# A change to a kernel

A Trainium2 kernel in raw Bass for eight cores. Each change is traced through the code before it is run; then its result is given, and at the end why.

## The inputs

From the reference program:

~~~python
D_MODEL = 1024
BATCH = 4
SEQ = 8192
DEPTH = 1
MEM_LEN = 256
BRANCH_WIDTH = D_MODEL // 2
POOL_WINDOWS = (2, 4, 8, 16)
POOL_GROUPS = len(POOL_WINDOWS)
POOL_GROUP_DIM = BRANCH_WIDTH // POOL_GROUPS
DIFF_HEADS = 8
DIFF_QK_DIM = D_MODEL // 32
DIFF_V_DIM = 2 * DIFF_QK_DIM
DIFF_QK_WIDTH = DIFF_HEADS * 2 * DIFF_QK_DIM
MEM_HEADS = 4
MEM_HEAD_DIM = BRANCH_WIDTH // MEM_HEADS
N_BRANCH = 3
Q_BLOCK = 128
LN_EPS = 1e-5
RMS_EPS = 1e-5
DEEPNORM_ALPHA = (2.0 * DEPTH) ** 0.25
DEEPNORM_BETA = (8.0 * DEPTH) ** -0.25
IN_WIDTHS = (BRANCH_WIDTH, BRANCH_WIDTH,
             DIFF_QK_WIDTH, DIFF_QK_WIDTH,
             BRANCH_WIDTH, BRANCH_WIDTH,
             BRANCH_WIDTH, BRANCH_WIDTH,
             N_BRANCH * D_MODEL)
IN_TOTAL = sum(IN_WIDTHS)
def setup_inputs(seed: int = 0) -> dict:
    key = jax.random.key(seed)
    ks = jax.random.split(key, 20)
    f32 = jnp.float32
    d = D_MODEL
    beta = DEEPNORM_BETA
    seg_scale = (beta, 1.0, 1.0, 1.0, beta, 1.0, 1.0, 1.0, 1.0)
    col_scale = jnp.concatenate([jnp.full((wdt,), sc, f32) for wdt, sc in zip(IN_WIDTHS, seg_scale)])
    w_in = jax.random.normal(ks[2], (DEPTH, d, IN_TOTAL), f32) * (d ** -0.5) * col_scale
    kv_scale = jnp.concatenate([jnp.ones((BRANCH_WIDTH,), f32), jnp.full((BRANCH_WIDTH,), beta, f32)])
    w_mem_kv = jax.random.normal(ks[3], (DEPTH, d, 2 * BRANCH_WIDTH), f32) * (d ** -0.5) * kv_scale
    return {
        "x": jax.random.normal(ks[0], (BATCH, SEQ, d), f32),
        "mem": jax.random.normal(ks[1], (BATCH, MEM_LEN, d), f32),
        "ln_in_g": 1.0 + 0.02 * jax.random.normal(ks[4], (d,), f32),
        "ln_in_b": 0.02 * jax.random.normal(ks[5], (d,), f32),
        "w_in": w_in,
        "b_gate": 0.01 * jax.random.normal(ks[6], (DEPTH, N_BRANCH * d), f32),
        "pool_w": jax.random.normal(ks[7], (DEPTH, POOL_GROUPS, POOL_GROUP_DIM, POOL_GROUP_DIM), f32) * (POOL_GROUP_DIM ** -0.5),
        "pool_scale": 1.0 + 0.02 * jax.random.normal(ks[8], (DEPTH, BRANCH_WIDTH), f32),
        "lambda_q1": 0.1 * jax.random.normal(ks[9], (DEPTH, DIFF_QK_DIM), f32),
        "lambda_k1": 0.1 * jax.random.normal(ks[10], (DEPTH, DIFF_QK_DIM), f32),
        "lambda_q2": 0.1 * jax.random.normal(ks[11], (DEPTH, DIFF_QK_DIM), f32),
        "lambda_k2": 0.1 * jax.random.normal(ks[12], (DEPTH, DIFF_QK_DIM), f32),
        "diff_norm_g": 1.0 + 0.02 * jax.random.normal(ks[13], (DEPTH, DIFF_V_DIM), f32),
        "w_mem_kv": w_mem_kv,
        "w_branch": jax.random.normal(ks[14], (DEPTH, N_BRANCH, BRANCH_WIDTH, d), f32) * (BRANCH_WIDTH ** -0.5) * beta,
        "w_out": jax.random.normal(ks[15], (DEPTH, d, d), f32) * (d ** -0.5) * beta,
        "ln_out_g": 1.0 + 0.02 * jax.random.normal(ks[16], (DEPTH, d), f32),
        "ln_out_b": 0.02 * jax.random.normal(ks[17], (DEPTH, d), f32),
    }
~~~

## The kernel

This version passes the check below. Parts that the changes do not touch are left out, as marked.

~~~python
import collections
import contextlib
import numpy as np
import concourse.bass as bass
import concourse.mybir as mybir
from concourse.bass_utils import run_bass_kernel_spmd
F32 = mybir.dt.float32
BF16 = mybir.dt.bfloat16
AF = mybir.ActivationFunctionType
ALU = mybir.AluOpType
AXX = mybir.AxisListType.X
D = 1024
SEQ = 8192
BATCH = 4
NCORES = 8
CH = 512
NSLOT = 8
HALO = 16
OWN = ([0, 3, 4, 7, 8, 11, 12, 15], [1, 2, 5, 6, 9, 10, 13, 14])
ALPHA = 2.0 ** 0.25
LAM_INIT = 0.8 - 0.6 * 1.0
LN_EPS = 1e-5
RMS_EPS = 1e-5
NEG_BIG = -30000.0
SLOPES = [2.0 ** (-(h + 1)) for h in range(8)]
SKIP_THRESH = 144.0
SLOTS = range(NSLOT)
LAST = NSLOT - 1
NORDER = (0, 2, 1)
GROUP = {"u": 0, "pz": 1, "q": 2, "k": 3, "v": 4, "dz": 5, "mq": 6, "mz": 7}
BLOCKS = ([("k", i) for i in range(4)] + [("q", i) for i in range(4)] + [("mk", i) for i in range(4)]
          + [(kind, i) for kind in ("dz", "mq", "mz", "u", "pz") for i in range(4)]
          + [("g", dt_, n) for dt_ in range(8) for n in NORDER])
BLOCKNO = {key: i for i, key in enumerate(BLOCKS)}
class Tally:
    def __init__(self, step=1):
        self.step = step
        self.at = {}
        self.n = 0
        self.counted = False
    def mark(self, key):
        self.n += self.step
        if self.counted:
            assert self.at[key] == self.n, key
        else:
            assert key not in self.at, key
            self.at[key] = self.n
    def __getitem__(self, key):
        return self.at[key] if self.counted else 1
class Dry:
    def wait_ge(self, *a, **k):
        return self
# ... lines 53 to 55 left out
def live(st_, si, kt, h, diag, j):
    if diag:
        return True
    for r in range(2):
        cq = OWN[r][j]
        kc = (OWN[r] if st_ == "own" else OWN[1 - r])[si]
        if kc > cq:
            continue
        if SLOPES[h] * (512 * (cq - kc) - 128 * kt - 127) <= SKIP_THRESH:
            return True
    return False
Step = collections.namedtuple("Step", "no j h ei store si pair diag halves first last load use begins")
def tile_of(s, half):
    return 2 * s.pair + half
def low(s, half):
    return 128 * tile_of(s, half) if s.diag else 0
# ... lines 72 to 96 left out
def lead_memory(j):
    out = []
    for i in range(4):
        out.append(("mq", j, i))
        if i:
            out += [("mo", j, i - 1), ("msum", j, i - 1)]
        out += [("z", "mz", j, i), ("ms", j, i, 0), ("ms", j, i, 1)]
    return out + [("mo", j, 3), ("msum", j, 3)]
def lead_merge(s):
    keys = [(s, dt_, n) for dt_ in range(8) for n in NORDER]
    out = [("g",) + keys[0]]
    for k, key in enumerate(keys):
        if k + 1 < len(keys):
            out.append(("g",) + keys[k + 1])
        out.append(("y",) + key)
    return out
def lead_outs(s):
    return [("out", s, tt, hf) for tt in range(4) for hf in range(2)]
def lead_pool(j):
    out = [("u", j, 0), ("u", j, 1)]
    for g in range(4):
        out.append(("z", "pz", j, g))
        if g:
            out.append(("pmap", j, g - 1))
        if 0 < g < 3:
            out.append(("u", j, g + 1))
    return out + [("pmap", j, 3)]
def lead_ln(s, order):
    tiles = [(st, tt) for st in order for tt in range(4)]
    out = [("ln1", s) + tiles[0], ("ln1", s) + tiles[1], ("ln3", s) + tiles[0]]
    for n, tile in enumerate(tiles):
        if n + 2 < 8:
            out.append(("ln1", s) + tiles[n + 2])
        if n + 1 < 8:
            out.append(("ln3", s) + tiles[n + 1])
        out.append(("T", s) + tile)
    return out
def lead_kv(s, st):
    return [("k", s, st, hp) for hp in range(4)] + [("v", s, st, tt) for tt in range(4)]
def braid(a, b):
    out, i, k = [], 0, 0
    while i < len(a) or k < len(b):
        if k >= len(b) or (i < len(a) and i * len(b) <= k * len(a)):
            out.append(a[i])
            i += 1
        else:
            out.append(b[k])
            k += 1
    return out
def lead(s):
    ln = lead_ln(s, ("oth", "own"))
    a, b = ln.index(("T", s, "oth", 3)) + 1, ln.index(("T", s, "own", 0))
    return ln[:a] + braid(lead_kv(s, "oth"), ln[a:b]) + ln[b:] + lead_kv(s, "own")
def tail(s):
    out = braid(lead_memory(s), lead_pool(s))
    if s == 0:
        out = ([("uh", 0, g) for g in range(4)] + [("mk", hd) for hd in range(4)] + [("mv", 0), ("mv", 1)]) + out
    if s < LAST:
        out += lead_merge(s) + lead_outs(s)
    return out
def plan_periods(n):
    tails = collections.deque(item for s in SLOTS for item in tail(s))
    leads = {}
    for j in SLOTS:
        early = [("q", j, 3)]
        if j == 0:
            early += [("ln1", 0, "halo", 0), ("ln3", 0, "halo", 0), ("T", 0, "halo", 0)]
        leads[j] = (early, collections.deque([("z", "dz", j, i) for i in range(4)] + (lead(j + 1) if j < LAST else [])),
                    [("q", j + 1, hp) for hp in range(3)] if j < LAST else [])
    total = sum(whole(item) for j in SLOTS for part in leads[j] for item in part) + sum(whole(item) for item in tails)
    rate = total / sum(n)
    spent, outs, vs = 0, 0, 0
    periods = []
    for j in SLOTS:
        early, todo, late = leads[j]
        out = list(early)
        spent += sum(whole(item) for item in out) + sum(whole(item) for item in todo) + sum(whole(item) for item in late)
        budget = max(0, rate * sum(n[:j + 1]) - spent)
        full = sum(pace(item) for item in todo)
        mine, given, since = 0, 0, 2
        while todo or (tails and (given < budget or j == LAST)):
            may_lead = (bool(todo) and not (todo[0][0] == "v" and outs % 8)
                        and not (todo[0][0] == "z" and j and (
                            since < 2 or (out[-1][0] == "g" and j) or (todo[0][3] == 3 and given < 40))))
            may_tail = bool(tails) and not (tails[0][0] == "out" and vs % 4)
            want_tail = not todo or (given < budget and given * full <= mine * budget)
            if may_tail and ((want_tail and not (may_lead and todo[0][0] == "z")) or not may_lead):
                item = tails.popleft()
                given += whole(item)
                outs += item[0] == "out"
                since += 1
            else:
                item = todo.popleft()
                mine += pace(item)
                vs += item[0] == "v"
                since = 0 if item[0] == "z" else since
            out.append(item)
        spent += given
        periods.append(out + late)
    return periods
WEIGHT = {"ms": 3, "mo": 2, "msum": 2, "y": 4, "uh": 3, "pmap": 2, "T": 4, "mb": 4, "pre": 4}
HALVED = ("k", "v", "q", "mq", "u", "z", "g", "out", "mk", "mv")
def weight(item):
    return 4 if item[0] in HALVED else WEIGHT.get(item[0], 0)
def whole(item):
    return 8 if item[0] in HALVED else 6 if item[0] == "msum" else weight(item)
def pace(item):
    return {"ln1": 2, "ln3": 4}.get(item[0], whole(item))
def follow(leads):
    out, due = [], []
    def settle(at):
        for d in [d for d in due if d[0] <= at]:
            out.append(d[1])
            due.remove(d)
    for i, item in enumerate(leads + [None] * 8):
        settle(i)
        if item is None:
            settle(i + 0.5)
            continue
        kind, rest = item[0], item[1:]
        if kind in HALVED:
            out.append(("pre", item))
        settle(i + 0.5)
        out.append(item)
        if kind == "z":
            due += [(i + 1.5, ("z2",) + rest), (i + 2.5, ("z3",) + rest)]
        elif kind == "g":
            due += [(i + 1.5, ("g2",) + rest)]
        elif kind == "msum":
            due += [(i + 2, ("mb",) + rest)]
        elif kind == "u":
            due += [(i + 1, ("win",) + rest), (i + 3, ("pl",) + rest)]
        elif kind == "out" and rest[2] == 1:
            due += [(i + 1, ("fin1",) + rest[:2]), (i + 3, ("fin3",) + rest[:2])]
        due.sort(key=lambda d: d[0])
    return out
def prologue_leads():
    ln = lead_ln(0, ("own", "oth"))
    own = lead_kv(0, "own") + [("q", 0, hp) for hp in range(3)]
    return ln[:15] + braid(own, ln[15:]) + lead_kv(0, "oth")
def plan_order(steps):
    order = follow(prologue_leads())
    end_prologue = len(order)
    prev, chain = None, []
    def values():
        order.append(("V", prev))
        for c in chain:
            c[0] -= 1
        while chain and chain[0][0] <= 0:
            order.append(chain.pop(0)[1])
        if prev.last:
            if prev.h % 2 == 0:
                order.extend(c[1] for c in chain)
                chain.clear()
            order.append(("E0", prev.j, prev.h))
            if prev.h % 2:
                a = (prev.j, prev.h // 2)
                chain.extend([n, (kind,) + a] for n, kind in
                             ((1, "E1"), (3, "E2"), (4, "E2b"), (6, "E3"), (8, "E4"), (10, "E5")))
    periods = plan_periods([len(steps[j]) for j in SLOTS])
    for j in SLOTS:
        todo = collections.deque(follow(periods[j]))
# ... lines 259 to 261 left out
        def other(upto, whole=False):
            nonlocal done, inside, opened
            while todo and (done < total * upto / n or (whole and inside)):
                item = todo.popleft()
                order.append(item)
                done += weight(item)
                inside = item[0] == "pre" or (inside and item != opened)
                if item[0] == "pre":
                    opened = item[1]
# ... lines 271 to 283 left out
    for item in follow(lead_merge(LAST) + lead_outs(LAST)):
# ... lines 285 to 293 left out
def build():
    nc = bass.Bass("TRN2", target_bir_lowering=False)
    es = contextlib.ExitStack()
    def din(name, shape, dt=F32):
        return nc.dram_tensor(name, list(shape), dt, kind="ExternalInput").ap()
# ... lines 299 to 324 left out
    out_own = nc.dram_tensor("out_own", [NSLOT * CH, D], F32, kind="ExternalOutput").ap()
    wbf_cb = nc.dram_tensor("wbf_cb", [len(BLOCKS), 128, 1088], BF16).ap()[:, :, 0:1024]
    wbf_v = nc.dram_tensor("wbf_v", [128, 4, 1088], BF16).ap()[:, :, 0:1024]
    wbf_mv = nc.dram_tensor("wbf_mv", [128, 4, 1088], BF16).ap()[:, :, 0:1024]
    wbf_br = nc.dram_tensor("wbf_br", [8, 128, 1600], BF16).ap()[:, :, 0:1536]
    wbf_out = nc.dram_tensor("wbf_out", [2, 128, 4, 1088], BF16).ap()[:, :, :, 0:1024]
    KTd = {s: nc.dram_tensor("ktd_" + s, [4, 128, NSLOT * CH], BF16).ap() for s in ("own", "oth")}
    Vd = {s: nc.dram_tensor("vd_" + s, [NSLOT * 4, 128, 512], BF16).ap() for s in ("own", "oth")}
    xTd = nc.dram_tensor("xtd", [NSLOT, 128, 8 * CH], BF16).ap()
    odd = nc.dram_tensor("odd", [NSLOT, 4, 128, CH], BF16).ap()
    hres = nc.dram_tensor("hres", [NSLOT * CH, D], F32).ap()
    sumd = nc.dram_tensor("sumd", [2, 1024], F32).ap()
    recd = nc.dram_tensor("recd", [2, 1024], F32).ap()
    def sb(name, shape, dt):
        return es.enter_context(nc.sbuf_tensor("sb_" + name, list(shape), dt))
    ps = es.enter_context(nc.psum_tensor("ps", [128, 4096], F32))
    def bank(k, n=512):
        return ps[:, k * 512:k * 512 + n]
    def bank_bf(k):
        return ps[:, k * 512:(k + 1) * 512].bitcast(BF16)
# ... lines 345 to 349 left out
    TK = sb("TK", [128, 256], BF16)
    TQ = sb("TQ", [128, 512], BF16)
# ... lines 352 to 365 left out
    mkT = sb("mkT", [128, 4, 256], BF16)
    mvb = sb("mvb", [128, 2, 512], BF16)
    uh = sb("uh", [128, 4, 128], F32)
    NW, NROW, NKV, NKST, NPT, NM = 6, 6, 3, 4, 2, 5
    wr = [sb("wr%d" % i, [128, 8, 128], BF16) for i in range(NW)]
    wv = [sb("wv%d" % i, [128, 8, 512], BF16) for i in range(2)]
    wbr = [sb("wbr%d" % i, [128, 3, 4, 128], BF16) for i in range(2)]
    row = [sb("row%d" % i, [128, D], F32) for i in range(NROW)]
# ... lines 374 to 379 left out
    QT = sb("QT", [128, 4, CH], BF16)
    QX = sb("QX", [128, 4, CH], BF16)
# ... lines 382 to 398 left out
    vbufs = [sb("vbuf%d" % i, [128, 4, 192], BF16) for i in range(NKV)]
    PTs = [sb("pt%d" % i, [128, 2, 1024], BF16) for i in range(NPT)]
    bmr = [sb("bmr%d" % i, [128, 512], F32) for i in range(2)]
    ea = sb("ea", [128, 2 * CH], F32)
    er = sb("er", [128, 2 * CH], F32)
    odst = ea[:, CH:CH + CH // 2].bitcast(BF16)
    esc = sb("esc", [128, 16], F32)
    erc = sb("erc", [128, 8], F32)
    memTb = merged[:, :, 0:256]
    STEPS, LOADS = plan_steps()
    ORDER, END_PRO, BEGIN_EPI = plan_order(STEPS)
    POS = {item: i for i, item in enumerate(ORDER)}
    for i, item in enumerate(ORDER):
        if item[0] == "S":
            POS.setdefault(item[:2], i)
    ALLSTEPS = [s for j in SLOTS for s in STEPS[j]]
    LASTSTEP = {(s.j, s.h): s for s in ALLSTEPS}
    def numbered(kinds):
        return {item: i for i, item in enumerate(it for it in ORDER if it[0] in kinds)}
    TILES = numbered(("ln1",))
    TILENO = {item[1:]: i for item, i in TILES.items()}
    TILEKEYS = list(TILENO)
    LNFIN = {item[1:]: i for item, i in numbered(("ln1", "fin1")).items()}
    TGKEYS = list(numbered(("g", "z")))
    TGNO = {item: i for i, item in enumerate(TGKEYS)}
    MGKEYS = list(numbered(("y", "z2")))
    MGNO = {item: i for i, item in enumerate(MGKEYS)}
    KST = list(numbered(("k", "v")))
    KNO = {key: i for i, key in enumerate(KST)}
    def uses(pairs):
        first, last = {}, {}
        for key, i in pairs:
            first.setdefault(key, i)
            last[key] = i
        return [(key, first[key], last[key]) for key in first]
    def block_of(item):
        kind = item[0]
        if kind == "k":
            return "k", item[1], item[3], item[2]
        if kind == "z":
            return item[1:]
        if kind == "uh":
            return item
        if kind in ("q", "mq", "u", "g", "mk"):
            return item
        return None
    def wide_of(item):
        if item[0] == "v":
            return item[:3]
        if item[0] == "mv":
            return ("mv",)
        if item[0] == "out":
            return "wo", item[1], item[3]
        return None
    WUSES = uses((block_of(it), i) for i, it in enumerate(ORDER) if block_of(it))
    WNO = {u[0]: i for i, u in enumerate(WUSES)}
    VUSES = uses((wide_of(it), i) for i, it in enumerate(ORDER) if wide_of(it))
    VNO = {u[0]: i for i, u in enumerate(VUSES)}
    BUSES = uses((it[1:3], i) for i, it in enumerate(ORDER) if it[0] == "y")
    BNO = {u[0]: i for i, u in enumerate(BUSES)}
    def row_of(item):
        if item[0] in ("ln1", "ln3"):
            return item[1:]
        if item[0] == "out":
            return item[1:3]
        if item[0] == "fin3":
            return item[1:]
        return None
    RUSES = uses((row_of(it), i) for i, it in enumerate(ORDER) if row_of(it))
    RNO = {u[0]: i for i, u in enumerate(RUSES)}
    BEGIN = {}
    def begin(place, first, what):
        BEGIN.setdefault(min(place, first - 1), []).append((first, what))
    for i, (key, first, _) in enumerate(WUSES):
        begin(max(WUSES[i - NW][2] if i >= NW else -1, first - 30), first, ("w", i))
    for i, (key, first, _) in enumerate(VUSES):
        begin(max(VUSES[i - 2][2] if i >= 2 else -1, first - 40), first, ("wv", i))
    for i, (key, first, _) in enumerate(BUSES):
        begin(max(BUSES[i - 2][2] if i >= 2 else -1, first - 40), first, ("wbr", i))
    for i, (key, first, _) in enumerate(RUSES):
        begin(RUSES[i - NROW][2] if i >= NROW else -1, first, ("row", i))
    for i, (j, h, st, si, s0, s1) in enumerate(LOADS):
        old = LOADS[i - NKV][5] if i >= NKV else None
        k0 = POS["k", j, st, h // 2] + 6 if si == j else -1
        v0 = POS["v", j, st, 3] + 6 if si == j else -1
        begin(max(POS["V", old] - 1 if old else -1, k0), POS["S", s0], ("kb", i))
        begin(max(POS["V", old] if old else -1, v0), POS["V", s0], ("vb", i))
    for s in SLOTS:
        begin(max(POS["g", s - 1, 7, NORDER[2]] if s else POS["uh", 0, 3], POS["T", s, "own", 3]), POS["mq", s, 0], ("xt", s))
        begin(max(POS["y", s - 1, 7, 1] if s else -1, POS["E5", s, 3]), POS["y", s, 0, 1], ("od", s))
    for j in SLOTS:
        begin(POS["V", STEPS[j - 2][-1]] if j >= 2 else -1, POS["S", STEPS[j][0]], ("bm", j))
    for todo in BEGIN.values():
        todo.sort()
    S, N = {}, {}
    for n in ("pe", "act", "dve", "pool"):
        S[n] = es.enter_context(nc.semaphore("done_" + n))
        N[n] = Tally()
    pe, act, dve, pool = S["pe"], S["act"], S["dve"], S["pool"]
    nPE, nACT, nDVE, nPOOL = N["pe"], N["act"], N["dve"], N["pool"]
    for n, k in (("w", NW), ("wv", 2), ("wbr", 2), ("row", NROW), ("kb", NKV), ("vb", NKV), ("bm", 2), ("kst", NKST)):
        for i in range(k):
            S[n, i] = es.enter_context(nc.semaphore("dma_%s%d" % (n, i)))
            N[n, i] = Tally(16)
    def block_number(key):
        if key[0] == "mk":
            return BLOCKNO[key]
        if key[0] == "k":
            return BLOCKNO["k", key[2]]
        return BLOCKNO[("u" if key[0] == "uh" else key[0],) + key[2:]]
    def cast_of(key):
        if key[0] in ("v", "mv"):
            return (key[0],)
        if key[0] == "wo":
            return "out", key[2], key[2] + 1
        b = block_number(key)
        return "cb", b // 4 * 4, b // 4 * 4 + 4
    NEED = {}
    for key, first, _ in WUSES + VUSES:
        NEED[cast_of(key)] = min(first, NEED.get(cast_of(key), first))
    for (s, dt_), first, _ in BUSES:
        c = ("br", dt_ // 4 * 4, dt_ // 4 * 4 + 4)
        NEED[c] = min(first, NEED.get(c, first))
    CASTS = sorted(NEED, key=NEED.get)
    NFIRST = 4
    CASTAT = {}
    for i, c in enumerate(CASTS[NFIRST:]):
        CASTAT.setdefault(NEED[CASTS[max(i - 2, min(i, 2))]], []).append(c)
    for c in CASTS:
        S["cast", c] = es.enter_context(nc.semaphore("cast_" + "_".join(map(str, c))))
        N["cast", c] = Tally(16)
    for i in range(4):
        S["qx", i] = es.enter_context(nc.semaphore("dma_qx%d" % i))
        N["qx", i] = Tally(16)
    for n in ("gb", "const", "csmall", "mem", "sum", "sumc", "rec", "recb", "xst", "xt", "od", "odt"):
        S[n] = es.enter_context(nc.semaphore("dma_" + n))
        N[n] = Tally(16)
    BANK = {}
    def psum(key, n=512):
        return bank(BANK.get(key, 7), n)
    def even_odd(t):
        return t[:, :].rearrange("p (b a c) -> p a b c", b=2, a=2)
    def rows_of(s, st):
        return xTt if st == "halo" or (s == 0 and st == "oth") else xT
    def freed(key):
        if key[0] == "z2":
            return "dve", ("z3",) + key[1:]
        return "pool", (("two" if key[3] == NORDER[1] else "merged",) + key[1:3])
    def reader(item):
        if item[0] == "ms" or (item[0] in ("T", "k") and POS[item] < END_PRO):
            return "act"
        return "dve"
    def tensor_program(e):
        lain = {}
        place = {"n": 0}
        def free(b):
            who, key = lain.pop(b, (None, None))
            if who == "act":
                e.wait_ge(act, nACT[key])
            elif who == "dve":
                e.wait_ge(dve, nDVE[key])
        def take(item, i):
            k = place["n"] % 8
            if END_PRO <= i < BEGIN_EPI:
                k = 6 + place["n"] % 2
            place["n"] += 1
            BANK[item] = k
            free(k)
            lain[k] = (reader(item), ("read", item))
            return k
        def group(item, out, pairs, part=None):
            half = len(pairs) // 2
            for n, (l, r) in enumerate(pairs):
                if part is None or part == n // half:
                    ins = e.matmul(out, lhsT=l, rhs=r, start=(n == 0), stop=(n == len(pairs) - 1))
            if part != 0:
                ins.then_inc(pe, 1)
                nPE.mark(item)
        def seen(x):
            if reader(x) == "act":
                e.wait_ge(act, nACT["read", x])
            else:
                e.wait_ge(dve, nDVE["read", x])
        def weights(item):
            u = WNO[block_of(item)]
            e.wait_ge(S["w", u % NW], N["w", u % NW][block_of(item)])
            return wr[u % NW]
        def wide(key):
            u = VNO[key]
            e.wait_ge(S["wv", u % 2], N["wv", u % 2][key])
            return wv[u % 2]
        e.wait_ge(S["csmall"], N["csmall"]["all"])
        for i, item in enumerate(ORDER):
# ... lines 592 to 626 left out
            elif kind == "V":
                s = item[1]
                if s.use == 0:
                    e.wait_ge(S["vb", s.load % NKV], N["vb", s.load % NKV][s.load])
                if s.first:
                    for b in (4, 5):
# ... lines 633 to 650 left out
            elif kind == "E4":
                e.wait_ge(dve, nDVE[("square",) + item[1:]])
                k = take(item, i)
                for qb in range(4):
                    ins = e.matmul(ps[:, k * 512 + 2 * qb:k * 512 + 2 * qb + 2], lhsT=ea[:, CH + qb * 128:CH + (qb + 1) * 128],
                                   rhs=blk[:, :], start=True, stop=True)
                ins.then_inc(pe, 1)
                nPE.mark(item)
            elif kind == "E5":
                e.wait_ge(pool, nPOOL[("E4",) + item[1:]])
                k = take(item, i)
                for qb in range(4):
# ... lines 663 to 780 left out
        for i, item in enumerate(ORDER):
# ... lines 782 to 837 left out
    def vector_program(e):
        def stats(src, n, key):
            st, mv = stt[n % 2], mvr[n % 6]
            e.bn_stats(out=st[:, 0:6], in_=src[:, 0:512]).then_inc(dve, 1)
            nDVE.mark(("bn0",) + key)
            e.bn_stats(out=st[:, 6:12], in_=src[:, 512:1024]).then_inc(dve, 1)
            nDVE.mark(("bn1",) + key)
            e.wait_ge(dve, nDVE[("bn1",) + key])
            e.bn_aggr(out=mv[:, 0:2], in_=st[:, 0:12]).then_inc(dve, 1)
            nDVE.mark(("aggr",) + key)
# ... lines 848 to 856 left out
        def constants():
            e.wait_ge(S["const"], N["const"]["all"])
            e.tensor_scalar(out=bg[:, :], in0=bg[:, :], scalar1=0.5, scalar2=None, op0=ALU.mult).then_inc(dve, 1)
            nDVE.mark("bg")
            e.tensor_scalar(out=psc[:, :], in0=psc[:, :], scalar1=0.5, scalar2=None, op0=ALU.mult).then_inc(dve, 1)
            nDVE.mark("psc")
            e.tensor_scalar(out=gsc[:, :], in0=gsc[:, :], scalar1=(1.0 - LAM_INIT) * 8.0 * 0.5, scalar2=None,
                            op0=ALU.mult).then_inc(dve, 1)
            nDVE.mark("gsc")
            e.tensor_tensor(out=lamt[:, 0:32], in0=lamt[:, 0:32], in1=lamt[:, 32:64], op=ALU.mult).then_inc(dve, 1)
            nDVE.mark("lam0")
            e.tensor_tensor(out=lamt[:, 64:96], in0=lamt[:, 64:96], in1=lamt[:, 96:128], op=ALU.mult).then_inc(dve, 1)
            nDVE.mark("lam1")
            e.wait_ge(dve, nDVE["lam1"])
# ... lines 871 to 882 left out
        for i, item in enumerate(ORDER):
# ... lines 884 to 886 left out
            if kind == "M":
                s = item[1]
                pt = PTs[s.no % NPT]
                for half in s.halves:
# ... lines 891 to 893 left out
                    e.tensor_tensor(out=part, in0=part, in1=maskb[:, :].unsqueeze(1).to_broadcast([128, 2, 128]),
                                    op=ALU.mult).then_inc(dve, 1)
                    nDVE.mark(("mask", s.no, half))
            elif kind == "E0":
                _, j, h = item
                e.wait_ge(pe, nPE["values", LASTSTEP[j, h].no])
                if h % 2 == 0:
                    if h:
                        e.wait_ge(S["od"], N["od"][j, h // 2 - 1])
                    elif j:
                        e.wait_ge(S["od"], N["od"][j - 1, 3])
                    e.tensor_copy(out=ea[:, :], in_=bank(4, 1024)).then_inc(dve, 1)
                else:
                    e.wait_ge(S["sum"], N["sum"][j, h - 1])
                    e.tensor_copy(out=ea[64:128, :], in_=bank(4, 1024)[64:128, :]).then_inc(dve, 1)
                    nDVE.mark(("values", j, h))
                    e.tensor_copy(out=er[0:1, :], in_=bank(4, 1024)[0:1, :]).then_inc(dve, 1)
                nDVE.mark(("acc", j, h))
            elif kind == "E2":
                _, j, hp = item
                e.wait_ge(S["sumc"], N["sumc"][j, hp])
                e.reciprocal(out=esc[:, :], in_=esc[:, :]).then_inc(dve, 1)
                nDVE.mark(("inv", j, hp))
                e.wait_ge(dve, nDVE["inv", j, hp])
                e.tensor_scalar(out=esc[:, :], in0=esc[:, :], scalar1=lamc[:, 0:1], scalar2=None, op0=ALU.mult).then_inc(dve, 1)
                nDVE.mark(("invlam", j, hp))
            elif kind == "E3":
                _, j, hp = item
                e.wait_ge(S["recb"], N["recb"][j, hp, 1])
                e.tensor_tensor(out=ea[:, :], in0=ea[:, :], in1=er[:, :], op=ALU.mult).then_inc(dve, 1)
                nDVE.mark(("maps", j, hp))
                e.wait_ge(dve, nDVE["maps", j, hp])
                e.tensor_tensor(out=ea[:, 0:CH], in0=ea[:, 0:CH], in1=ea[:, CH:2 * CH], op=ALU.add).then_inc(dve, 1)
                nDVE.mark(("difference", j, hp))
                e.wait_ge(dve, nDVE["difference", j, hp])
                e.tensor_tensor(out=ea[:, CH:2 * CH], in0=ea[:, 0:CH], in1=ea[:, 0:CH], op=ALU.mult).then_inc(dve, 1)
                nDVE.mark(("square", j, hp))
                e.wait_ge(dve, nDVE["square", j, hp])
                e.wait_ge(dve, nDVE["z3", "dz", j, hp])
                e.scalar_tensor_tensor(out=ea[:, 0:CH], in0=ea[:, 0:CH], scalar=gsc[:, 0:1], in1=szd[:, hp, :], op0=ALU.mult,
                                       op1=ALU.mult).then_inc(dve, 1)
                nDVE.mark(("gated", j, hp))
            elif kind == "E4":
                _, j, hp = item
                e.wait_ge(pe, nPE[item])
                e.tensor_scalar(out=erc[:, :], in0=psum(item, 8), scalar1=64.0 * RMS_EPS, scalar2=None, op0=ALU.add).then_inc(dve, 1)
                nDVE.mark(("read", item))
            elif kind == "E5":
                _, j, hp = item
                e.wait_ge(dve, nDVE["gated", j, hp])
                e.wait_ge(pe, nPE[item])
                e.tensor_tensor(out=odst, in0=psum(item), in1=ea[:, 0:CH], op=ALU.mult).then_inc(dve, 1)
                nDVE.mark(("read", item))
            elif kind == "ln1":
                key = item[1:]
                u, n = RNO[key], LNFIN[key]
                e.wait_ge(S["row", u % NROW], N["row", u % NROW][key])
                stats(row[u % NROW], n, key)
            elif kind == "ln3":
# ... lines 953 to 955 left out
                if t == 0:
                    e.wait_ge(S["gb"], N["gb"]["in"])
                e.wait_ge(dve, nDVE[("aggr",) + key])
                e.scalar_tensor_tensor(out=r[:, :], in0=r[:, :], scalar=mv[:, 0:1], in1=gin[:, :], op0=ALU.subtract,
                                       op1=ALU.mult).then_inc(dve, 1)
                nDVE.mark(("centred",) + key)
                if t >= 2:
# ... lines 963 to 975 left out
            elif kind == "T" and reader(item) == "dve":
# ... lines 977 to 979 left out
                if st == "oth" and tt == 0:
                    e.wait_ge(S["xst"], N["xst"][s - 1])
                e.wait_ge(pe, nPE[item])
                e.tensor_copy(out=dst, in_=src).then_inc(dve, 1)
# ... lines 984 to 1078 left out
            elif kind == "pl":
                _, j, g = item
                W = HALO + CH
# ... lines 1082 to 1148 left out
    def gpsimd_program(e):
# ... lines 1150 to 1159 left out
        def cast(c):
            dst, src = {"cb": (wbf_cb, w_cb), "v": (wbf_v, w_v), "mv": (wbf_mv, w_mv), "br": (wbf_br, w_br),
                        "out": (wbf_out, w_out)}[c[0]]
            if len(c) == 3:
                dst, src = dst[c[1]:c[2]], src[c[1]:c[2]]
            e.dma_start(out=dst, in_=src).then_inc(S["cast", c], 16)
            N["cast", c].mark("all")
# ... lines 1167 to 1172 left out
        for i, item in enumerate(ORDER):
# ... lines 1174 to 1182 left out
                e.tensor_scalar(out=mv[:, 2:3], in0=mv[:, 1:2], scalar1=LN_EPS if kind == "ln1" else 4.0 * LN_EPS,
                                scalar2=None, op0=ALU.add).then_inc(pool, 1)
# ... lines 1185 to 1192 left out
            elif kind == "win":
                _, j, g = item
                W = HALO + CH
                U = uT[g % 2]
# ... lines 1197 to 1230 left out
    def sync_program(e):
        def load(what, i):
# ... lines 1233 to 1290 left out
            elif what == "vb":
# ... lines 1292 to 1300 left out
                e.dma_start(out=vbufs[i % NKV][:, :, 64:128], in_=Vd[st][si * 4:(si + 1) * 4, :, h * 64:(h + 1) * 64]
                            .rearrange("kt p c -> p kt c")).then_inc(S["vb", i % NKV], 16)
                N["vb", i % NKV].mark(i)
            elif what == "xt":
                e.wait_ge(pe, nPE["g", i - 1, 7, NORDER[2]] if i else nPE["uh", 0, 3])
                e.wait_ge(S["xst"], N["xst"][i])
                e.dma_start(out=xTt[:, :, :].rearrange("p a b -> p (a b)"), in_=xTd[i, :, :]).then_inc(S["xt"], 16)
                N["xt"].mark(i)
            elif what == "od":
                if i:
                    e.wait_ge(pe, nPE["y", i - 1, 7, 1])
                e.wait_ge(S["od"], N["od"][i, 3])
                e.dma_start(out=o_diff[:, :, :], in_=odd[i, :, :, :].rearrange("h p c -> p h c")).then_inc(S["odt"], 16)
                N["odt"].mark(i)
            elif what == "bm":
# ... lines 1316 to 1321 left out
        first = [what for _, what in BEGIN.get(-1, [])]
        load(*first[0])
        e.dma_start(out=gin[:, :], in_=g_in).then_inc(S["gb"], 16)
        N["gb"].mark("gin")
        e.dma_start(out=bin_[:, :], in_=b_in).then_inc(S["gb"], 16)
        N["gb"].mark("in")
        load(*first[1])
        for n, (dst, src) in enumerate(consts):
            e.dma_start(out=dst[:, :], in_=src).then_inc(S["const"], 16)
            N["const"].mark(n if n < len(consts) - 1 else "all")
        for what in first[2:]:
            load(*what)
        e.wait_ge(S["gb"], N["gb"]["in"])
        e.dma_start(out=gout[:, :], in_=g_out).then_inc(S["gb"], 16)
        N["gb"].mark("gout")
        e.dma_start(out=bout[:, :], in_=b_out).then_inc(S["gb"], 16)
        N["gb"].mark("out")
        for i, item in enumerate(ORDER):
            kind = item[0]
            if kind in ("k", "v"):
                n = KNO[item]
# ... lines 1343 to 1349 left out
                else:
                    _, s, st, tt = item
                    dst = Vd[st][s * 4 + tt, :, :]
                    e.wait_ge(dve, nDVE["read", item])
                e.dma_start(out=dst, in_=kst[n % NKST][:, :]).then_inc(S["kst", n % NKST], 16)
                N["kst", n % NKST].mark(item)
            elif kind == "ln3" and item[2] == "own":
# ... lines 1357 to 1359 left out
                e.dma_start(out=hres[key[0] * CH + key[2] * 128:key[0] * CH + (key[2] + 1) * 128, :],
                            in_=row[u % NROW][:, :]).then_inc(S["row", u % NROW], 16)
                N["row", u % NROW].mark(("stored", key))
            elif kind == "fin3":
                key = item[1:]
                u = RNO[key]
                e.wait_ge(dve, nDVE[("rows",) + key])
                e.dma_start(out=out_own[key[0] * CH + key[1] * 128:key[0] * CH + (key[1] + 1) * 128, :],
                            in_=row[u % NROW][:, :]).then_inc(S["row", u % NROW], 16)
                N["row", u % NROW].mark(("stored", key))
            elif kind == "q":
# ... lines 1371 to 1376 left out
            elif kind == "E0":
                key = item[1:]
                e.wait_ge(dve, nDVE[("acc",) + key])
                t = ea[64:65, :] if key[1] % 2 == 0 else er[0:1, :]
                e.dma_start(out=sumd[key[1] % 2:key[1] % 2 + 1, :], in_=t).then_inc(S["sum"], 16)
                N["sum"].mark(key)
            elif kind == "T" and item[2:] == ("own", 3):
                if reader(item) == "act":
                    e.wait_ge(act, nACT["read", item])
                else:
                    e.wait_ge(dve, nDVE["read", item])
                e.dma_start(out=xTd[item[1], :, :], in_=xT[:, :, :].rearrange("p a b -> p (a b)")).then_inc(S["xst"], 16)
                N["xst"].mark(item[1])
            elif kind == "E5":
                _, j, hp = item
                e.wait_ge(dve, nDVE["read", item])
                e.dma_start(out=odd[j, hp, :, :], in_=odst).then_inc(S["od"], 16)
                N["od"].mark((j, hp))
            elif kind == "E1":
                _, j, hp = item
                e.wait_ge(S["sum"], N["sum"][j, 2 * hp + 1])
                e.dma_start(out=esc[:, :], in_=sumd.rearrange("g (a b) -> (g a) b", b=16)).then_inc(S["sumc"], 16)
                N["sumc"].mark((j, hp))
            elif kind == "E2":
                key = item[1:]
                e.wait_ge(dve, nDVE[("invlam",) + key])
                e.dma_start(out=recd.rearrange("g (a b) -> (g a) b", b=16), in_=esc[:, :]).then_inc(S["rec"], 16)
                N["rec"].mark(key)
            elif kind == "E2b":
                key = item[1:]
                e.wait_ge(S["rec"], N["rec"][key])
                for hl in range(2):
                    e.dma_start(out=er[64 * hl:64 * hl + 64, :], in_=recd[hl:hl + 1, :].to_broadcast([64, 1024])
                                ).then_inc(S["recb"], 16)
                    N["recb"].mark(key + (hl,))
            for _, (what, n) in BEGIN.get(i, []):
                load(what, n)
        for u in range(len(RUSES) - NROW, len(RUSES)):
            e.wait_ge(S["row", u % NROW], N["row", u % NROW]["stored", RUSES[u][0]])
    programs = (tensor_program, scalar_program, vector_program, gpsimd_program, sync_program)
    for program in programs:
# ... lines 1418 to 1452 left out
    own = OWN[r]
# ... lines 1454 to 1481 left out
_NC_CACHE = {}
def kernel(x, mem, ln_in_g, ln_in_b, w_in, b_gate, pool_w, pool_scale, lambda_q1, lambda_k1,
# ... lines 1484 to 1486 left out
    mem = np.asarray(mem, f)
# ... lines 1488 to 1492 left out
    def tiled(w):
        return w.reshape(-1, 128, w.shape[1]).transpose(1, 0, 2)
    blocks = []
    for key in BLOCKS:
# ... lines 1497 to 1505 left out
    common = {
# ... lines 1507 to 1516 left out
        "dng": np.ascontiguousarray(np.tile(np.asarray(diff_norm_g, f)[0], 2).reshape(128, 1)),
# ... lines 1518 to 1523 left out
        own, oth = OWN[r], OWN[1 - r]
# ... lines 1525 to 1551 left out
~~~

## The check

Each version is built for the chip and then run in the instruction-level simulator with its race detector on. The run must end, and the outputs must be finite and agree with the reference within bounds. A version can fail by a data race, a semaphore race, a deadlock, NaN or inf, wrong values, a read of memory that it has not written, or a refusal by the build. The simulator fills memory that was never written with NaN and refuses most reads of bytes that still belong to an earlier tile.

## Change 1, to the kernel above

~~~diff
--- before.py
+++ after.py
@@ -125,10 +125,10 @@
     tiles = [(st, tt) for st in order for tt in range(4)]
     out = [("ln1", s) + tiles[0], ("ln1", s) + tiles[1], ("ln3", s) + tiles[0]]
     for n, tile in enumerate(tiles):
+        if n + 1 < 8:
+            out.append(("ln3", s) + tiles[n + 1])
         if n + 2 < 8:
             out.append(("ln1", s) + tiles[n + 2])
-        if n + 1 < 8:
-            out.append(("ln3", s) + tiles[n + 1])
         out.append(("T", s) + tile)
     return out
 def lead_kv(s, st):
@@ -165,7 +165,7 @@
                     [("q", j + 1, hp) for hp in range(3)] if j < LAST else [])
     total = sum(whole(item) for j in SLOTS for part in leads[j] for item in part) + sum(whole(item) for item in tails)
     rate = total / sum(n)
-    spent, outs, vs = 0, 0, 0
+    spent, outs, vs, rows = 0, 0, 0, 0
     periods = []
     for j in SLOTS:
         early, todo, late = leads[j]
@@ -175,10 +175,10 @@
         full = sum(pace(item) for item in todo)
         mine, given, since = 0, 0, 2
         while todo or (tails and (given < budget or j == LAST)):
-            may_lead = (bool(todo) and not (todo[0][0] == "v" and outs % 8)
+            may_lead = (bool(todo) and not (todo[0][0] in ("v", "ln1") and outs % 8)
                         and not (todo[0][0] == "z" and j and (
-                            since < 2 or (out[-1][0] == "g" and j) or (todo[0][3] == 3 and given < 40))))
-            may_tail = bool(tails) and not (tails[0][0] == "out" and vs % 4)
+                            since < 2 or (out[-1][0] == "g" and j) or (todo[0][3] == 3 and given < 56))))
+            may_tail = bool(tails) and not (tails[0][0] == "out" and (vs % 4 or rows > 1))
             want_tail = not todo or (given < budget and given * full <= mine * budget)
             if may_tail and ((want_tail and not (may_lead and todo[0][0] == "z")) or not may_lead):
                 item = tails.popleft()
@@ -189,6 +189,7 @@
                 item = todo.popleft()
                 mine += pace(item)
                 vs += item[0] == "v"
+                rows += (item[0] == "ln1") - (item[0] == "ln3")
                 since = 0 if item[0] == "z" else since
             out.append(item)
         spent += given
@@ -245,14 +246,16 @@
         while chain and chain[0][0] <= 0:
             order.append(chain.pop(0)[1])
         if prev.last:
-            if prev.h % 2 == 0:
-                order.extend(c[1] for c in chain)
-                chain.clear()
+            while prev.h % 2 == 0 and chain and 4 * chain[0][1][1] + chain[0][1][2] <= 4 * prev.j + prev.h // 2 - 2:
+                order.append(chain.pop(0)[1])
+            if prev.h % 2:
+                while chain and chain[0][1][0] not in ("E4", "E5"):
+                    order.append(chain.pop(0)[1])
             order.append(("E0", prev.j, prev.h))
             if prev.h % 2:
                 a = (prev.j, prev.h // 2)
                 chain.extend([n, (kind,) + a] for n, kind in
-                             ((1, "E1"), (3, "E2"), (4, "E2b"), (6, "E3"), (8, "E4"), (10, "E5")))
+                             ((2, "E1"), (4, "E2"), (6, "E2b"), (10, "E3"), (12, "E4"), (14, "E5")))
     periods = plan_periods([len(steps[j]) for j in SLOTS])
     for j in SLOTS:
         todo = collections.deque(follow(periods[j]))
@@ -366,7 +369,7 @@
     mkT = sb("mkT", [128, 4, 256], BF16)
     mvb = sb("mvb", [128, 2, 512], BF16)
     uh = sb("uh", [128, 4, 128], F32)
-    NW, NROW, NKV, NKST, NPT, NM = 6, 6, 3, 4, 2, 5
+    NW, NROW, NKV, NKST, NPT, NM = 6, 5, 3, 4, 2, 5
     wr = [sb("wr%d" % i, [128, 8, 128], BF16) for i in range(NW)]
     wv = [sb("wv%d" % i, [128, 8, 512], BF16) for i in range(2)]
     wbr = [sb("wbr%d" % i, [128, 3, 4, 128], BF16) for i in range(2)]
@@ -399,9 +402,9 @@
     vbufs = [sb("vbuf%d" % i, [128, 4, 192], BF16) for i in range(NKV)]
     PTs = [sb("pt%d" % i, [128, 2, 1024], BF16) for i in range(NPT)]
     bmr = [sb("bmr%d" % i, [128, 512], F32) for i in range(2)]
-    ea = sb("ea", [128, 2 * CH], F32)
+    ea2 = [sb("ea%d" % i, [128, 2 * CH], F32) for i in range(2)]
     er = sb("er", [128, 2 * CH], F32)
-    odst = ea[:, CH:CH + CH // 2].bitcast(BF16)
+    odst2 = [ea[:, CH:CH + CH // 2].bitcast(BF16) for ea in ea2]
     esc = sb("esc", [128, 16], F32)
     erc = sb("erc", [128, 8], F32)
     memTb = merged[:, :, 0:256]
@@ -466,6 +469,7 @@
         return None
     RUSES = uses((row_of(it), i) for i, it in enumerate(ORDER) if row_of(it))
     RNO = {u[0]: i for i, u in enumerate(RUSES)}
+    LAG = 6
     BEGIN = {}
     def begin(place, first, what):
         BEGIN.setdefault(min(place, first - 1), []).append((first, what))
@@ -476,16 +480,16 @@
     for i, (key, first, _) in enumerate(BUSES):
         begin(max(BUSES[i - 2][2] if i >= 2 else -1, first - 40), first, ("wbr", i))
     for i, (key, first, _) in enumerate(RUSES):
-        begin(RUSES[i - NROW][2] if i >= NROW else -1, first, ("row", i))
+        begin(RUSES[i - NROW][2] + 2 * LAG if i >= NROW else -1, first, ("row", i))
     for i, (j, h, st, si, s0, s1) in enumerate(LOADS):
         old = LOADS[i - NKV][5] if i >= NKV else None
-        k0 = POS["k", j, st, h // 2] + 6 if si == j else -1
-        v0 = POS["v", j, st, 3] + 6 if si == j else -1
+        k0 = POS["k", j, st, h // 2] + 2 * LAG if si == j else -1
+        v0 = POS["v", j, st, 3] + 2 * LAG if si == j else -1
         begin(max(POS["V", old] - 1 if old else -1, k0), POS["S", s0], ("kb", i))
         begin(max(POS["V", old] if old else -1, v0), POS["V", s0], ("vb", i))
     for s in SLOTS:
-        begin(max(POS["g", s - 1, 7, NORDER[2]] if s else POS["uh", 0, 3], POS["T", s, "own", 3]), POS["mq", s, 0], ("xt", s))
-        begin(max(POS["y", s - 1, 7, 1] if s else -1, POS["E5", s, 3]), POS["y", s, 0, 1], ("od", s))
+        begin(max(POS["g", s - 1, 7, NORDER[2]] if s else POS["uh", 0, 3], POS["T", s, "own", 3] + 2 * LAG), POS["mq", s, 0], ("xt", s))
+        begin(max(POS["y", s - 1, 7, 1] if s else -1, POS["E5", s, 3] + 2 * LAG), POS["y", s, 0, 1], ("od", s))
     for j in SLOTS:
         begin(POS["V", STEPS[j - 2][-1]] if j >= 2 else -1, POS["S", STEPS[j][0]], ("bm", j))
     for todo in BEGIN.values():
@@ -651,6 +655,7 @@
             elif kind == "E4":
                 e.wait_ge(dve, nDVE[("square",) + item[1:]])
                 k = take(item, i)
+                ea = ea2[item[2] % 2]
                 for qb in range(4):
                     ins = e.matmul(ps[:, k * 512 + 2 * qb:k * 512 + 2 * qb + 2], lhsT=ea[:, CH + qb * 128:CH + (qb + 1) * 128],
                                    rhs=blk[:, :], start=True, stop=True)
@@ -897,11 +902,12 @@
             elif kind == "E0":
                 _, j, h = item
                 e.wait_ge(pe, nPE["values", LASTSTEP[j, h].no])
+                ea = ea2[h // 2 % 2]
                 if h % 2 == 0:
-                    if h:
-                        e.wait_ge(S["od"], N["od"][j, h // 2 - 1])
+                    if h >= 4:
+                        e.wait_ge(S["od"], N["od"][j, h // 2 - 2])
                     elif j:
-                        e.wait_ge(S["od"], N["od"][j - 1, 3])
+                        e.wait_ge(S["od"], N["od"][j - 1, h // 2 + 2])
                     e.tensor_copy(out=ea[:, :], in_=bank(4, 1024)).then_inc(dve, 1)
                 else:
                     e.wait_ge(S["sum"], N["sum"][j, h - 1])
@@ -919,6 +925,7 @@
                 nDVE.mark(("invlam", j, hp))
             elif kind == "E3":
                 _, j, hp = item
+                ea = ea2[hp % 2]
                 e.wait_ge(S["recb"], N["recb"][j, hp, 1])
                 e.tensor_tensor(out=ea[:, :], in0=ea[:, :], in1=er[:, :], op=ALU.mult).then_inc(dve, 1)
                 nDVE.mark(("maps", j, hp))
@@ -942,7 +949,7 @@
                 _, j, hp = item
                 e.wait_ge(dve, nDVE["gated", j, hp])
                 e.wait_ge(pe, nPE[item])
-                e.tensor_tensor(out=odst, in0=psum(item), in1=ea[:, 0:CH], op=ALU.mult).then_inc(dve, 1)
+                e.tensor_tensor(out=odst2[hp % 2], in0=psum(item), in1=ea2[hp % 2][:, 0:CH], op=ALU.mult).then_inc(dve, 1)
                 nDVE.mark(("read", item))
             elif kind == "ln1":
                 key = item[1:]
@@ -1336,7 +1343,12 @@
         N["gb"].mark("gout")
         e.dma_start(out=bout[:, :], in_=b_out).then_inc(S["gb"], 16)
         N["gb"].mark("out")
-        for i, item in enumerate(ORDER):
+        for i in range(len(ORDER) + LAG):
+            for _, (what, n) in BEGIN.get(i, []):
+                load(what, n)
+            if i < LAG:
+                continue
+            item = ORDER[i - LAG]
             kind = item[0]
             if kind in ("k", "v"):
                 n = KNO[item]
@@ -1377,7 +1389,7 @@
             elif kind == "E0":
                 key = item[1:]
                 e.wait_ge(dve, nDVE[("acc",) + key])
-                t = ea[64:65, :] if key[1] % 2 == 0 else er[0:1, :]
+                t = ea2[key[1] // 2 % 2][64:65, :] if key[1] % 2 == 0 else er[0:1, :]
                 e.dma_start(out=sumd[key[1] % 2:key[1] % 2 + 1, :], in_=t).then_inc(S["sum"], 16)
                 N["sum"].mark(key)
             elif kind == "T" and item[2:] == ("own", 3):
@@ -1390,7 +1402,7 @@
             elif kind == "E5":
                 _, j, hp = item
                 e.wait_ge(dve, nDVE["read", item])
-                e.dma_start(out=odd[j, hp, :, :], in_=odst).then_inc(S["od"], 16)
+                e.dma_start(out=odd[j, hp, :, :], in_=odst2[hp % 2]).then_inc(S["od"], 16)
                 N["od"].mark((j, hp))
             elif kind == "E1":
                 _, j, hp = item
@@ -1409,8 +1421,6 @@
                     e.dma_start(out=er[64 * hl:64 * hl + 64, :], in_=recd[hl:hl + 1, :].to_broadcast([64, 1024])
                                 ).then_inc(S["recb"], 16)
                     N["recb"].mark(key + (hl,))
-            for _, (what, n) in BEGIN.get(i, []):
-                load(what, n)
         for u in range(len(RUSES) - NROW, len(RUSES)):
             e.wait_ge(S["row", u % NROW], N["row", u % NROW]["stored", RUSES[u][0]])
     programs = (tensor_program, scalar_program, vector_program, gpsimd_program, sync_program)
~~~

### Trace

1. The hunks, in the diff's order.
 - `lead_ln`: `ln3` of tile n+1 now precedes `ln1` of tile n+2.
 - `plan_periods`: a `rows` count; `ln1` is held back inside a group of eight outs; an out waits for `rows <= 1`; 40 becomes 56.
 - `plan_order`: the flush at an even head takes only items two pairs old, an odd head flushes E1 to E3, and the chain delays become 2, 4, 6, 10, 12, 14.
 - NROW goes from 6 to 5.
 - `ea`/`odst` become pairs `ea2`/`odst2`, while `er`, `esc`, `erc`, `sumd` and `recd` stay single.
 - LAG = 6: sync handles item i-6 at trip i, after the loads of i; the `begin` places gain 12.
 - E0, E3, E4, E5 pick `ea2[hp % 2]`, and E0 waits for the `od` of two pairs back.
 - The old loads at the loop's end are removed.

2. Space. One row of 4 KiB per partition goes (1024 fp32) and one `ea` of 4 KiB comes (1024 fp32). The net is zero.

3. Row ring. Does a row load wait for a store that sync issues later? A store of item p goes out at trip p+6, so the load must sit at p+7 or later, while `begin` clips it to first-1. The new lead runs ln1 t0, ln1 t1, ln3 t0, then blocks of (ln3, ln1, T). ln3 t0 is local index 2 and ln1 t5 is index 13. The distance is 11, which is at least 8. Across outs, one pending tile A may share its slot with the next `ln1`, since four out rows lie between. Its `ln3` is not barred by `outs % 8`, and the pacing test brings it in early among the outs. No certain cycle follows. The final wait names the last five rows; outs and `own` tiles all mark "stored".

4. Pair buffers. E0 even of pair hp writes `ea2[hp % 2]`, last used by pair hp-2. The flush `4*...<= 4*prev.j + prev.h//2 - 2` puts that pair's E5 before it, and `N["od"][j, h // 2 - 2]` (or `[j - 1, h // 2 + 2]`) waits for the store to be read out. The E4 matmul picks the same index, and E5 writes and the store reads `odst2[hp % 2]`. The names agree.

5. `er` is single. E0 odd writes `er[0:1]`, and E3 of the older pair reads `er`. The odd flush places E3 first, and E3 itself waits for "maps" on `dve`. That order holds on VectorE, provided E3 of the older pair is at the head of what gets flushed.

6. `sumd` is single too. Its row 0 is written by sync at every even E0 and both rows are read at E1. Does E1 of a pair still precede the next even E0? The old flush emptied the whole chain before an even E0; that guarantee is gone. What remains is the delay of 2 for E1, but `while chain and chain[0][0] <= 0` pops only from the front of the list.

7. Steps per head at j = 0. The only chunks are si = 0 of "own" and of "oth", each four key tiles in two pairs (`tile_of` is `2 * s.pair + half`). So a head has at most 4 steps, hence at most 4 V items. `plan_steps` is partly left out, but the `Step` fields and `tile_of` bound it. For h >= 2 the slopes are at most 1/8, and `live` gives at most 0.125 * 385 = 48 at r = 1, under 144. All four are present.

8. The chain by hand at j = 0.
 - After E0(0,1): E1=2, E2=4, E2b=6, E3=10, E4=12, E5=14, all for pair 0.
 - Head 2, four V: E1 pops at the second and E2 at the fourth. E0(0,2): the bound is 0+1-2 = -1, so nothing is flushed.
 - Head 3, four more V (8): E2b pops at 6. Before E0(0,3), the odd loop pops E3 (2 left) and stops at E4. The chain is E4=4, E5=6.
 - E0(0,3), then pair 1 is appended behind them: E4(0)=4, E5(0)=6, E1(1)=2, E2(1)=4, E2b(1)=6 and so on.
 - Head 4, four V: E1(1) reaches 0 at the second, but the front is E4(0) with 2, so nothing pops. At the fourth, E4(0) pops and E5(0) has 2 left, so the loop stops.
 - E0(0,4): the bound is 0+2-2 = 0. E5(0) has key 0 and pops. E1(1) has key 1, so the loop stops.
 - `("E0", 0, 4)` is emitted with E1(1) still in the chain. E1(1) comes out after head 5's first V.

9. What sync then does. At E0(0,4) it waits for `nDVE["acc", 0, 4]` and issues the DMA of `ea2[0][64:65, :]` into `sumd[0:1]`, adding 16 to `sum`. Later, at E1(1), it does `e.wait_ge(S["sum"], N["sum"][j, 2 * hp + 1])`, which is head 3, value 4 * 16 = 64. Head 4's increments take the same semaphore from 64 towards 80.

10. Is head 3's sum DMA known complete before head 4's is issued? VectorE's E0(0,4) waits for `values` on `pe` and for `od` of (0,0). `od` of (0,0) comes from E5(0), whose own waits are "gated" and `pe`. None of these waits for `sum` at 64; E0(0,3) on VectorE waits only for head 2, value 48. Sync's issue order does not supply it: the Trainium skill on DMA says completion is not FIFO per issuing engine, and that two DMAs in flight on one semaphore let a wait pass on the other's partial increments. So the wait for 64 can be met by increments of both head 3 and head 4.

11. The memory side. E1(1) reads all of `sumd` while head 4's write to row 0 is not waited for (that would need 80). The write and the read are unordered. If the write lands first, pair 1's even head is normalised by head 4's sums. The wait is executed before that read is issued.

12. Does a larger j hide this? No: slot 0 runs first. There may be a second spot of the same sort. In long periods E5(hp-1) comes before E0 of pair hp, which waits for `od` of hp-2 while hp-1's store may be in flight on the same `od` semaphore.

13. Could the lag hang sync earlier? E0(0,4) on VectorE needs `od` (0,0), sent at trip E5+6, and E0 directly follows E5. A load in that short window would have to wait for work behind E0(0,4). The `kb`/`vb` loads tied to head 4's last V lie before E5. Other loads depend partly on left-out lines of `load`; no cycle shows.

14. Forecast. The broken order around `sumd` in slot 0 is fixed by the counts, so it is met on every schedule. The wait on `sum` at 64 with head 4's DMA also in flight comes first, then the unordered `sumd` write and read, then wrong values for heads 2 and 3 of slot 0. A semaphore race is the likeliest first report, a data race on `sumd` the next.

Verdict before the run: it fails with a semaphore race (chance of passing: 6 in 100).

### Result

The version failed with a semaphore race.

~~~text
SemaphoreRace: SP (I-33033) waits for semaphore $159 dma_sum >= 64, which can be met by SP (I-32992) (incremented it to 64) and also by SP (I-33024) (incremented it to 80): on hardware the wait may pass after either.
~~~

## Trying a fix

Steps 8 to 11 found it: `dma_sum >= 64` is E1(1)'s wait, I-32992 is head 3's DMA, and I-33024 is head 4's, raising it to 80. E1 must precede the next even E0, whose write must await `sumc`. Step 12's `od` stores get a wait too.

~~~diff
--- before.py
+++ after.py
@@ -247,5 +247,5 @@
             order.append(chain.pop(0)[1])
         if prev.last:
-            while prev.h % 2 == 0 and chain and 4 * chain[0][1][1] + chain[0][1][2] <= 4 * prev.j + prev.h // 2 - 2:
+            while prev.h % 2 == 0 and chain and (chain[0][1][0] == "E1" or 4 * chain[0][1][1] + chain[0][1][2] <= 4 * prev.j + prev.h // 2 - 2):
                 order.append(chain.pop(0)[1])
             if prev.h % 2:
@@ -1390,4 +1390,6 @@
                 key = item[1:]
                 e.wait_ge(dve, nDVE[("acc",) + key])
+                if key[1] % 2 == 0 and key != (0, 0):
+                    e.wait_ge(S["sumc"], N["sumc"][(key[0], key[1] // 2 - 1) if key[1] else (key[0] - 1, 3)])
                 t = ea2[key[1] // 2 % 2][64:65, :] if key[1] % 2 == 0 else er[0:1, :]
                 e.dma_start(out=sumd[key[1] % 2:key[1] % 2 + 1, :], in_=t).then_inc(S["sum"], 16)
@@ -1403,4 +1405,6 @@
                 _, j, hp = item
                 e.wait_ge(dve, nDVE["read", item])
+                if (j, hp) != (0, 0):
+                    e.wait_ge(S["od"], N["od"][(j, hp - 1) if hp else (j - 1, 3)])
                 e.dma_start(out=odd[j, hp, :, :], in_=odst2[hp % 2]).then_inc(S["od"], 16)
                 N["od"].mark((j, hp))
~~~

At an even head the front of the chain becomes E1 once older pairs are gone, so sync waits for `sum` before the next DMA adds to it. The `sumc` wait orders the read of `sumd` before its rewrite, and each `od` increment follows the earlier one. Both waits name DMAs that sync issued before, so they add no cycle, and no space. What remains is a hidden fault of the lag or the row ring, where lines are left out. Chance of passing: 71 in 100.

The patched version passed the check.

The run confirms that emitting E1 before the next even E0, with the `sumc` wait, cures the fault; the patched version was not run on a chip. No run tested the `od` wait alone. "the front of the chain becomes E1" does not hold everywhere: in long heads, and by step 8 at head 2 of slot 0, E1 has already popped by its delay. The patch gives up overlap: an even head's send waits for E1's read, and one `od` store for the last.

## Why change 1 failed

A wait for a count is safe when a further increment is ordered after the wait, or after the increments that it counted; the next even head's send had neither order. The Trainium skill on DMA warns of the same early pass. The old flush supplied both orders, as E1 and E2 of the pair ran first, and E2 followed the read of `sumd`. On a chip, E1 could read the next head's sums in row 0.

The trace in hindsight. The forecast was right. Steps 8 to 10 decided it. Step 1 is false at "the `begin` places gain 12": `k0` and `v0` go from 6 to 12 and so gain 6, and the `w`, `wv`, `wbr` and `bm` places gain nothing. Step 7 is false where it calls `plan_steps` "partly left out": its definition is not printed at all, so the step count is an inference; the result bears out the order drawn from it. The `sumd` overlap of step 11 was not separately reported. Step 12's `od` doubt was not reported either: the patched version adds a wait there, so its pass does not show whether the checker would have objected. The patched version also closes step 13's hang doubt for the check.

To carry over. When a change lets a deferred consumer slip past the next producer, replay the queue by hand and check every semaphore and scratch row they share; doubling one buffer does not double the others.
